# A change to a kernel

A Trainium2 kernel in raw Bass. Each change is traced through the code before it is run; then its result is given, and at the end why.

## The inputs

From the reference program:

~~~python
D_MODEL = 1024
BATCH = 1
SEQ = 512
DEPTH = 2
CHUNK = 64
EPS = 1e-6
HEAD_DIM = 64
H_A = D_MODEL // (2 * HEAD_DIM)
A_PREV_CHUNKS = 8
MAX_REL_DIST = 256
H_B = D_MODEL // (2 * HEAD_DIM)
H_B_KV = H_B // 4
B_WINDOW = 128
B_PREV_CHUNKS = B_WINDOW // CHUNK
ATTN_PROJ = 3 * H_A * HEAD_DIM + H_B * HEAD_DIM + 2 * H_B_KV * HEAD_DIM
D_INNER = 2 * D_MODEL
SSM_HEAD_DIM = 64
SSM_HEADS = D_INNER // SSM_HEAD_DIM
SSM_GROUPS = 4
SSM_STATE = 128
SSM_CONV = 4
SSD_CHUNK = 64
SSM_CONV_CH = D_INNER + 2 * SSM_GROUPS * SSM_STATE
SSM_PROJ = D_INNER + SSM_CONV_CH + SSM_HEADS
D_FF = ((8 * D_MODEL // 3 + 127) // 128) * 128
FFN_CONV = 3
N_A_LAYERS = DEPTH // 2
N_B_LAYERS = DEPTH - N_A_LAYERS
CONV_WIDTH = 31
DIFF_HEADS = 8
DIFF_HEAD_DIM = 64
DIFF_V_DIM = 2 * DIFF_HEAD_DIM
ROT_DIM = DIFF_HEAD_DIM // 4
ROPE_THETA = 500000.0
Q_BLOCK = 128
MEM_TOKENS = 256
MEM_HEADS = 4
MEM_HEAD_DIM = D_MODEL // MEM_HEADS
FFN_HIDDEN = -(-(8 * D_MODEL) // (3 * 256)) * 256
def setup_inputs(seed=0):
    out = dict(first_inputs(seed))
    for name, value in second_inputs(seed + 1).items():
        if name != "x":
            out[name + "_2"] = value
    return out
def setup_inputs(seed=0):
    import zlib
    import numpy as np
    out = dict(_drawn_inputs(seed))
    spreads = {}
    factors = {'q_norm_a': 7.153,
     'k_norm_a': 7.672,
     'q_norm_b': 5.0,
     'k_norm_b': 4.255,
     'ffn_conv_b': 3.245,
     'norm_mix_2': 5.823,
     'norm_mem_2': 8.0,
     'norm_ffn_2': 4.509,
     'norm_final_2': 25.63,
     'conv_b_pw1_2': 8.0,
     'conv_b_dw_2': 4.812,
     'conv_ln_g_2': 4.957,
     'conv_ln_b_2': 8.0,
     'conv_b_pw2_2': 5.491,
     'kv_norm_2': 6.828,
     'diff_lambda_q1_2': 3.634,
     'diff_lambda_k1_2': 7.067,
     'diff_lambda_k2_2': 7.846,
     'diff_subln_g_2': 170.124,
     'sinks': 64.0}
    for name, (base, spread) in spreads.items():
        noise = np.random.default_rng([zlib.crc32(name.encode()), seed]).standard_normal(out[name].shape)
        drawn = base * np.exp(spread * noise) if base else spread * noise
        out[name] = __import__('jax').numpy.asarray(drawn.astype(out[name].dtype))
    for name, factor in factors.items():
        out[name] = (out[name] * factor).astype(out[name].dtype)
    return out
~~~

## The kernel

This version passes the check below. Parts that the changes do not touch are left out, as marked.

~~~python
import math
from contextlib import ExitStack
import numpy as np
import concourse.bass as bass
from concourse import mybir
F32 = mybir.dt.float32
F32R = mybir.dt.float32r
BF16 = mybir.dt.bfloat16
I32 = mybir.dt.int32
ALU = mybir.AluOpType
ACT = mybir.ActivationFunctionType
AX_X = mybir.AxisListType.X
ds = bass.ds
P = 128
S = 512
D = 1024
KD = D // P
# ... lines 18 to 25 left out
M = 256
# ... lines 27 to 31 left out
BANKS = 4
# ... lines 33 to 35 left out
RING = 4
PROBS = 4
# ... lines 38 to 60 left out
NCST = sum(n for _, n in CONSTS)
# ... lines 62 to 69 left out
        self.slab0, self.chunk0 = slab0, chunk0
# ... lines 71 to 78 left out
        st = Stream(name, chunks, kc, slab, chunk)
# ... lines 80 to 104 left out
ALL = ("attn", "ffn0", "ssm", "ffn1", "conf", "mem0", "glu0", "diff", "mem1", "glu1", "final")
OF = {"attn": ("attn_in", "attn_out0", "attn_out1"), "ffn0": ("ffn_in0", "ffn_out0"), "ssm": ("ssm_in", "ssm_out"),
      "ffn1": ("ffn_in1", "ffn_out1"), "conf": ("pw1", "mem_k0", "mem_v0", "pw2"), "mem0": ("mem_q0", "mem_out0"),
      "glu0": ("glu_in0", "glu_out0"), "diff": ("diff_in", "mem_kv1", "diff_out"),
      "mem1": ("mem_q1", "mem_out1"), "glu1": ("glu_in1", "glu_out1"), "final": ()}
GAIN = {"attn": "norm_mix0", "ffn0": "norm_ffn0", "ssm": "norm_mix1", "ffn1": "norm_ffn1", "conf": "norm_mix2_0",
        "mem0": "norm_mem2_0", "glu0": "norm_ffn2_0", "diff": "kv_norm", "mem1": "norm_mem2_1",
        "glu1": "norm_ffn2_1", "final": "norm_final"}
def build(nc, A, out, stages=ALL):
# ... lines 114 to 116 left out
    with ExitStack() as ctx:
        sems = {}
        def sem(name):
            if name not in sems:
                sems[name] = ctx.enter_context(nc.semaphore(name))
            return sems[name]
        base = (nc.sbuf_base + 63) // 64 * 64
        cursor = [base]
        def sb(name, shape, dt=F32):
            t = nc.alloc_sbuf_tensor_at(name, list(shape), dt, offset=cursor[0])
            n = int(np.prod(shape[1:])) * (2 if dt == BF16 else 4)
            cursor[0] += (n + 31) // 32 * 32
            assert cursor[0] <= nc.sbuf_usable_end, (name, cursor[0] - nc.sbuf_usable_end)
            return t
# ... lines 131 to 147 left out
        acc = sb("acc", [P, S])
# ... lines 149 to 178 left out
        rel_t = sb("rel_t", [P, 8, 640])
# ... lines 180 to 182 left out
        cst = sb("cst", [P, NCST])
# ... lines 184 to 186 left out
        m_v = sb("m_v", [P, M // P, D])
        behind_m = cursor[0]
        cursor[0] = a_common
        d_q = sb("d_q", [P, KD, S])
        cursor[0] = behind_m
        d_k = sb("d_k", [P, RING, S])
# ... lines 193 to 199 stand in the diff
        lam_e = sb("lam_e", [P, 4])
        o_r = sb("o_r", [P, NT * KD])
        o_diag = a_pt_t
# ... lines 203 to 244 left out
        bank = [ctx.enter_context(nc.psum_tensor(f"bank{i}", [P, 512], F32)) for i in range(8)]
# ... lines 246 to 250 left out
        w_landed = [sem(f"w_landed{i}") for i in range(SLOTS)]
        w_split = sem("w_split")
        w_half = sem("w_half")
        w_used = sem("w_used")
        bank_free = sem("bank_free")
        const_first, const_in = sem("const_first"), sem("const_in")
        x_in = [sem(f"x_in{c}") for c in range(KD)]
        init_done = sem("init_done")
        x_sq, x_hi, x_lo, x_acc = (sem(n) for n in ("x_sq", "x_hi", "x_lo", "x_acc"))
        acc_zero = sem("acc_zero")
        nrm_sum, nrm_root, nrm_ready = (sem(n) for n in ("nrm_sum", "nrm_root", "nrm_ready"))
        dve_step = sem("dve_step")
        f_tap, f_conv, f_silu, f_prod, f_hi, f_lo = (sem(n) for n in ("f_tap", "f_conv", "f_silu", "f_prod", "f_hi", "f_lo"))
        out_ready, out_done = sem("out_ready"), sem("out_done")
        q_sq, q_sum, q_root, q_rec, q_bc, q_ready = (
            sem(n) for n in ("q_sq", "q_sum", "q_root", "q_rec", "q_bc", "q_ready"))
        b_score, b_max, b_exp, b_sink, b_turn, b_copied, b_pv, b_rec, b_otok, b_ot, b_oh, b_ol = (
            sem(n) for n in ("b_score", "b_max", "b_exp", "b_sink", "b_turn", "b_copied", "b_pv", "b_rec", "b_otok", "b_ot",
                             "b_oh", "b_ol"))
        v_turned, v_ready = sem("v_turned"), sem("v_ready")
        a_score, a_max, a_exp, a_prob, a_turn, a_pt, a_pv, a_oh, a_ol = (
            sem(n) for n in ("a_score", "a_max", "a_exp", "a_prob", "a_turn", "a_pt", "a_pv", "a_oh", "a_ol"))
        cst_in, cst_ready, sink_in, sink_ready, rel_done = (
            sem(n) for n in ("cst_in", "cst_ready", "sink_in", "sink_ready", "rel_done"))
        rel_in = [sem(f"rel_in{h}") for h in range(8)]
# ... lines 276 to 328 left out
        def released(k):
# ... lines 330 to 334 left out
            if kind == "values":
                return v_ready, 2 + VALUES.index(n) + 1
# ... lines 337 to 351 left out
        def mem_units():
            units, groups = [], []
            for h in range(KD // 2):
                first = len(units)
                for t in range(NT):
                    scores = [(m_q[:, 2 * h + k, t * P:(t + 1) * P], m_k[:, 2 * h + k, :], 0, M) for k in range(2)]
                    u = Unit(scores, M, 0.0625)
                    u.pv = [(m_v[:, kt, (2 * h + d) * P:(2 * h + d + 1) * P], kt, 2 * h + d, 0, P, t)
# ... lines 360 to 364 left out
        def diff_units():
            units, groups = [], []
            for h in range(KD):
                first = len(units)
                for t in range(NT):
                    nk = P * (t + 1)
                    for comp in range(2):
                        lo, hi = 64 * comp, 64 * comp + 64
                        u = Unit([(d_q[lo:hi, h, t * P:(t + 1) * P], d_k[lo:hi, h % RING, 0:nk], 0, nk),
                                  (ident_b[:], masks_b[:, 1, :], nk - P, P)], nk, 0.125)
                        u.pv = [(d_v[:, h % RING, kt * P:(kt + 1) * P], kt, h, 0, P, t) for kt in range(t + 1)]
# ... lines 376 to 378 left out
        UNITS["diff"] = diff_units()
# ... lines 380 to 404 left out
        def share_of(k):
            return s_ea0[:, k, :] if k < 2 else s_ea[:, k % 4, :]
# ... lines 407 to 416 stand in the diff
            sem(n) for n in ("c_gate", "c_sig", "c_dia", "c_pe", "c_step", "c_done", "c_out"))
        c_msum, c_mrow, c_cent, c_csq, c_vsum, c_rec, c_norm, c_silu = (
            sem(n) for n in ("c_msum", "c_mrow", "c_cent", "c_csq", "c_vsum", "c_rec", "c_norm", "c_silu"))
        s_padded, s_tap, s_conv, s_v, s_e, s_e0, s_tp, s_tokd, s_eld = (
            sem(n) for n in ("s_padded", "s_tap", "s_conv", "s_v", "s_e", "s_e0", "s_tp", "s_tokd", "s_eld"))
        s_made, s_taken, s_state, s_xw_d, s_xd_d, s_scaled = (sem(n) for n in ("s_made", "s_taken", "s_state", "s_xw_d", "s_xd_d", "s_scaled"))
        s_bc, s_exp, s_mask, s_dec, s_cp, s_m, s_y, s_yb, s_yz, s_sq, s_sum, s_root, s_rec, s_dia, s_spread, s_yn = (
            sem(n) for n in ("s_bc", "s_exp", "s_mask", "s_dec", "s_cp", "s_m", "s_y", "s_yb", "s_yz", "s_sq", "s_sum",
                             "s_root", "s_rec", "s_dia", "s_spread", "s_yn"))
        s_part = sem("s_part")
        s_yh, s_yl, s_zd, s_split, s_low = (sem(n) for n in ("s_yh", "s_yl", "s_zd", "s_split", "s_low"))
        block = ctx.enter_context(nc.Block())
        @block.sync
        def _(sp):
            def load_stream(st):
                w = A["w_" + st.name]
                def turn(i, chunks):
                    for j in range(chunks):
                        for t in range(st.per):
# ... lines 436 to 439 left out
                            src = w[ds(4 * i + j, 1), :, ks] if not isinstance(i, int) \
                                else w[4 * i + j:4 * i + j + 1, :, ks]
                            sp.dma_start(w_raw[:, slot, 0:st.width], src.rearrange("a p n -> (a p) n")) \
# ... lines 443 to 451 left out
        def _(pool):
# ... lines 453 to 457 left out
            pool.affine_select(out=ident[:], in_=ident[:], compare_op=ALU.not_equal, fill=1.0, base=0,
# ... lines 459 to 464 left out
            def attn_stream(st):
                for c in range(st.chunks):
                    if 3 <= c < 11:
                        pool.dma_start(rel_t[:, c - 3, :], A["rel_t"][c - 3]).then_inc(rel_in[c - 3], 16)
                    if 6 <= c < 14:
# ... lines 470 to 473 left out
                        pool.tensor_scalar(rel_t[:, h, :], rel_t[:, h, :], 8.0, None, ALU.mult).then_inc(rel_done, 1)
                        pool.wait_ge(rel_done, 2 * h + 1)
                        pool.tensor_tensor(rel_t[:, h, S:], rel_t[:, h, S:], masks_b[:, 0, :], ALU.add).then_inc(rel_done, 1)
# ... lines 477 to 539 left out
            def ssm_scan():
                for n in range(KI):
# ... lines 542 to 548 left out
                    for g, r in items:
                        if r == 3:
                            ssm_inputs(g)
                        elif r == 5:
                            ssm_values(g)
                        elif r == 7:
# ... lines 555 to 562 left out
        def _(pe):
# ... lines 564 to 566 left out
            def gemm(st, hi, lo, n, ready, after=None, peel=0, tail=0, start=0, stop=None, after_i=None):
                def chunk(c, j, i):
                    b = bank[(st.chunk0 + j) % BANKS][:, 0:n]
# ... lines 570 to 594 left out
            def v_turn(src, v, new, n, bnk):
                pe.wait_ge(bank_free, new)
                pe.wait_ge(v_ready, v + 1)
# ... lines 598 to 600 left out
            def attention(units, groups, peers=1, out=None):
# ... lines 602 to 621 left out
                def turn(m):
                    u = units[peers * (m + 1) - 1]
                    src = a_prob_t[:, peers * m % PROBS, :]
# ... lines 625 to 662 left out
            def attn():
                st, first, wo = ST["attn_in"], ST["attn_out0"], ST["attn_out1"]
                x0 = KD * nrm[0]
                def projections():
                    for c in range(18):
# ... lines 668 to 670 left out
                        pe.wait_ge(bank_free, BANKS + place - 1)
# ... lines 672 to 682 left out
                    for c in range(KD):
# ... lines 684 to 686 left out
                        pe.wait_ge(bank_free, BANKS + place - 1)
# ... lines 688 to 699 left out
                def feed(n):
                    for _ in range(n):
                        next(work, None)
# ... lines 703 to 707 left out
                def spread(c):
                    g, i = place_of(c)
                    pe.wait_ge(q_rec, 2 * g + 2)
                    pe.matmul(bank[7][:], heads[:, i * P:(i + 1) * P], acc[0:32, :], start=True, stop=True).then_inc(q_bc, 1)
                def values(c):
                    pe.wait_ge(bank_free, BANKS + st.chunk0 + c + 1)
# ... lines 714 to 727 left out
                def score(m):
# ... lines 729 to 734 left out
                    for half in range(2):
                        lo, hi = 64 * half, 64 * half + 64
                        q = b_q[lo:hi, pair - 4 if is_rel(m) else 4 + pair, t * P:(t + 1) * P]
                        k = b_k[lo:hi, pair - 4 if is_rel(m) else 4, k0:k0 + nk]
# ... lines 739 to 749 left out
                def outputs(m):
                    pair, t = m // NT, m % NT
                    k0, nk = keys_of(m)
                    if t == 0:
                        pe.wait_ge(v_ready, 2 + 1 + max(pair - 3, 0))
# ... lines 755 to 757 left out
                    for half in range(2):
# ... lines 759 to 761 left out
                        for kt in range(nk // P):
                            v0 = k0 + kt * P + 64 * half
                            mm = pe.matmul(bank[6][:, o:o + 64], b_pt[:, u % 4, kt * P:(kt + 1) * P], b_v[:, vs, v0:v0 + 64],
                                           start=(kt == 0), stop=(kt == nk // P - 1), skip_group_check=True)
                    mm.then_inc(b_pv, 1)
                for x in range(SLOT0):
                    feed(EARLY[x])
# ... lines 769 to 772 left out
                for m in range(BM + 2):
                    if m < BM:
                        score(m)
                    for f in range(3):
                        x = SLOT0 + 3 * m + f
                        feed(attn_fed(x) - attn_fed(x - 1))
# ... lines 779 to 787 left out
            def mem(l):
                gemm(ST[f"mem_q{l}"], xh, xl, S, x_ready(KD * nrm[0]), first_sum, peel=4)
                keep_clock(6)
                pe.wait_ge(bank_free, BANKS + ST[f"mem_q{l}"].chunk0 + KD)
                pe.wait_ge(v_ready, 2 + vt[0])
# ... lines 793 to 795 left out
            def diff():
                st, kv, wo = ST["diff_in"], ST["mem_kv1"], ST["diff_out"]
                units, _ = UNITS["diff"]
                x0 = KD * nrm[0]
                u0, t0, g0, v0 = au[0], at[0], ag[0], vt[0]
                def chunk(st, c, hi, lo, n, ready):
# ... lines 802 to 804 left out
                    pe.wait_ge(bank_free, BANKS + place - 1)
                    pe.wait_ge(w_split, SLOTS + st.slab0 + c + 1)
                    for k in range(KD):
# ... lines 808 to 811 left out
                        pe.matmul(b, wh, lo[:, k, 0:n], start=False, stop=False)
# ... lines 813 to 829 left out
                    for c in range(KD, 2 * KD):
                        yield from chunk(kv, c, m_hi, m_lo, M, lambda k: None)
                work = projections()
# ... lines 833 to 849 stand in the diff
                def score(m):
                    if m % NT == 0:
                        pe.wait_ge(r_done, 2 + 2 * (m // NT + 1))
# ... lines 853 to 861 left out
                def turn(m):
                    src = a_prob_t[:, 2 * m % PROBS, :]
# ... lines 864 to 866 left out
                    for kt in range(m % NT + 1):
                        mm = pe.transpose(bank[4][:, kt * P:(kt + 1) * P], src[:, kt * P:(kt + 1) * P], ident[:])
                    mm.then_inc(a_turn, 1)
                def outputs(m):
                    h = m // NT
                    if m % NT == 0:
                        pe.wait_ge(v_ready, 2 + v0 + h + 1)
# ... lines 874 to 892 left out
                def turn_memory(c):
                    v = v0 + c
                    if c == KD:
                        pe.wait_ge(o_raw, KD)
                    pe.wait_ge(bank_free, BANKS + kv.chunk0 + c + 1)
                    pe.wait_ge(v_ready, v + 1)
                    src = d_turn[:, c % 2 * M:(c % 2 + 1) * M]
                    for t in range(M // P):
                        mm = pe.transpose(bank[5 + c % 2][:, t * P:(t + 1) * P], src[:, t * P:(t + 1) * P], ident[:])
                    mm.then_inc(v_turned, 1)
# ... lines 903 to 913 stand in the diff
                    if m < DM:
                        score(m)
# ... lines 916 to 928 stand in the diff
                        out(s - 2)
                    feed(n)
                feed(8 * 4 * KD)
                work = memory_values()
                for c in range(KD, 2 * KD):
                    feed(8)
# ... lines 935 to 947 left out
                pe.wait_ge(bank_free, BANKS + wo.chunk0)
                gemm(wo, oh, ol, S, lambda k: pe.wait_ge(a_ol, g0 + k + 1))
            def conf():
                st, mk, mv = ST["pw1"], ST["mem_k0"], ST["mem_v0"]
                x0, g0 = KD * nrm[0], ag[0]
                def chunk(st, c, hi, lo, n, ready):
                    place = st.chunk0 + c
                    b = bank[place % BANKS][:, 0:n]
# ... lines 956 to 958 left out
                    for k in range(KD):
# ... lines 960 to 963 left out
                        pe.matmul(b, wh, lo[:, k, 0:n], start=False, stop=False)
# ... lines 965 to 968 left out
                def values(half):
                    pe.wait_ge(bank_free, mv.chunk0 + 2 * half + 2)
                    for pair in range(KD // 2):
                        o = mv.slab0 + 4 * half + pair
                        pe.wait_ge(w_split, SLOTS + o + 1)
                        for t in range(M // P):
                            b = bank[(mv.chunk0 + 2 * half + t) % BANKS]
# ... lines 976 to 993 left out
                def feed(n):
                    for _ in range(n):
                        next(work, None)
# ... lines 997 to 999 left out
                def conv(p):
                    pe.wait_ge(bank_free, BANKS + st.chunk0 + 2 * p + 2)
# ... lines 1002 to 1021 left out
                for p in range(1, KD):
# ... lines 1023 to 1028 left out
                    elif p == KD - 2:
                        feed(KD)
                mean(KD - 3)
                feed(6 * KD)
                mean(KD - 2)
                feed(2 * KD)
                mean(KD - 1)
                for c in range(KD):
                    feed(1)
# ... lines 1038 to 1040 left out
                feed(2 * KD)
                gemm(ST["pw2"], oh, ol, S, lambda k: pe.wait_ge(a_ol, g0 + k + 1))
                ag[0] += KD
            def ssm():
                st = ST["ssm_in"]
                of = lambda t: slice(t * P, (t + 1) * P)
                def item(g, r):
# ... lines 1048 to 1053 left out
                    if r < 4 or r == 5:
                        src = s_xbc[:, 8 + 4 * g + r] if r < 4 else s_xbc[:, g]
                        for t in range(NT):
                            mm = pe.transpose(b[:, of(t)], src[:, of(t)], ident[:])
                    elif r == 4:
# ... lines 1059 to 1066 left out
                def after(c, j):
# ... lines 1068 to 1070 left out
                    if c == 31:
                        pe.wait_ge(s_v, 1)
                        for n, src in enumerate((s_dt[:, 0, :], s_acs, s_dt[:, 1, :])):
                            for t in range(NT):
                                pe.transpose(bank[4][:, (NT * n + t) * SSMH:(NT * n + t + 1) * SSMH], src[:, of(t)],
# ... lines 1076 to 1078 left out
                    if c == 26:
                        pe.wait_ge(bank_free, BANKS + st.chunk0 + 24)
# ... lines 1081 to 1110 left out
                def heads_out(f):
# ... lines 1112 to 1120 left out
                    for t in range(NT):
                        for half in range(2):
                            k, lo = 2 * f + half, 64 * half
# ... lines 1124 to 1126 left out
                        for half in range(2 if t else 0):
                            k, lo = 2 * f + half, 64 * half
# ... lines 1129 to 1145 left out
                pe.wait_ge(bank_free, BANKS + st.chunk0 + st.chunks)
# ... lines 1147 to 1169 left out
            def x_ready(base):
                return lambda k: pe.wait_ge(x_lo, base + k + 1)
            def norm_sum():
                nrm[0] += 1
                pe.wait_ge(x_acc, KD * nrm[0])
                pe.matmul(NORM_BANK[:], ones[:], acc[:], start=True, stop=True).then_inc(nrm_sum, 1)
# ... lines 1176 to 1184 left out
            for s in stages:
                if s == "attn":
                    attn()
                elif s.startswith("mem"):
                    mem(int(s[3]))
                elif s == "diff":
                    diff()
                elif s == "conf":
                    conf()
                elif s == "ssm":
                    ssm()
                elif s.startswith("ffn"):
                    ffn("ffn_in" + s[3], "ffn_out" + s[3])
                elif s.startswith("glu"):
                    ffn("glu_in" + s[3], "glu_out" + s[3])
                elif s == "final":
                    norm_sum()
        @block.vector
        def _(dve):
# ... lines 1204 to 1211 left out
            def add_square(k, j):
                dve.wait_ge(x_sq, k + 1)
                dve.wait_ge(x_acc, k)
                dve.tensor_tensor(acc[:], acc[:], sq[:, j % 2, :], ALU.add).then_inc(x_acc, 1)
            def zero_acc():
                if nrm[0]:
                    dve.wait_ge(nrm_sum, nrm[0])
                dve.memset(acc[:], 0.0).then_inc(acc_zero, 1)
# ... lines 1220 to 1225 left out
            def residual(st, gain, bias=None):
                zero_acc()
                k0 = KD * nrm[0]
                def chunk(c, j, i):
                    b = bank[(st.chunk0 + j) % BANKS]
# ... lines 1231 to 1235 left out
                    dve.wait_ge(bank_free, BANKS + st.chunk0 + c + 1)
# ... lines 1237 to 1243 left out
            def attention(units, groups, peers=1, out=None, lam=None):
# ... lines 1245 to 1248 left out
                for s_ in range(U + 6):
# ... lines 1250 to 1265 left out
                    if 0 <= r < U:
# ... lines 1267 to 1274 left out
                        elif r % 2 == 0:
                            step(dve.tensor_scalar(pr, pr, a_stat[:, 4, cs], None, ALU.mult))
                        else:
                            step(dve.tensor_scalar(a_stat[:, 4, cs], a_stat[:, 4, cs], lam, None, ALU.mult))
# ... lines 1279 to 1292 left out
            def mem(l, s):
                q = ST[f"mem_q{l}"]
                norm_recip()
                def query(c, j, i):
                    dve.wait_ge(w_used, SLOTS + q.slab0 + c + 1)
                    dve.tensor_tensor(row(m_q, c), bank[(q.chunk0 + j) % BANKS][:], rstd[:], ALU.mult)\
                        .then_inc(bank_free, 1)
                each(dve, KD, query)
                attention(*UNITS["mem"])
                residual(ST[f"mem_out{l}"], new_x(nxt[s]))
            def diff(s):
                st, kv = ST["diff_in"], ST["mem_kv1"]
# ... lines 1305 to 1311 stand in the diff
                c3 = float(np.float32(two_pi - c1 - c2))
# ... lines 1313 to 1319 stand in the diff
                    step(dve.tensor_scalar(turns, turns, magic, None, ALU.subtract))
                    for part in (c1, c2, c3):
                        step(dve.scalar_tensor_tensor(ang, turns, -part, ang, ALU.mult, ALU.add))
                    dve.tensor_scalar(ang, ang, 3.1415925, -3.1415925, ALU.min, ALU.max).then_inc(tab_red, 1)
                def tables():
                    dve.wait_ge(tab_sin, 2)
                    step(dve.tensor_tensor(turns, turns, turns, ALU.mult))
                    dve.tensor_scalar(cosine[:], turns, -2.0, 1.0, ALU.mult, ALU.add).then_inc(tab_done, 1)
# ... lines 1328 to 1335 left out
                def evict(c):
                    if c < 3 * KD:
# ... lines 1338 to 1340 left out
                        if c % 3 == 2:
                            if h:
                                dve.wait_ge(v_turned, v0 + h)
                            dst = d_turn
                        else:
                            dst = d_q[:, h, :] if c % 3 else d_k[:, h % RING, :]
# ... lines 1347 to 1353 left out
                    else:
                        dve.wait_ge(v_turned, v0 + c if c == KD else v0 + c - 1)
# ... lines 1356 to 1358 left out
                    while done[0] < min(diff_fed(m, f) // KD, 4 * KD):
                        evict(done[0])
                        done[0] += 1
# ... lines 1362 to 1370 stand in the diff
                    dve.tensor_tensor(dst, dst, c_rope, ALU.add).then_inc(r_done, 1)
                def peak(m):
                    for n in (2 * m, 2 * m + 1):
# ... lines 1374 to 1378 left out
                def weigh(m):
# ... lines 1380 to 1388 left out
                    step(dve.tensor_scalar(a_stat[:, 4, nx], a_stat[:, 4, nx], lam, None, ALU.mult))
                    dve.scalar_tensor_tensor(first, second, a_stat[:, 4, nx], first, ALU.mult, ALU.add)\
                        .then_inc(a_prob, 1)
                def raw(g):
                    dve.wait_ge(a_pv, t0 + NT * (g + 1))
                    dve.tensor_copy(d_q[:, g, :], bank[5][:]).then_inc(o_raw, 1)
# ... lines 1395 to 1400 left out
                def normed(g):
                    dve.wait_ge(o_bc, g + 1)
                    dve.scalar_tensor_tensor(d_q[:, g, :], d_q[:, g, :], col("subln"), bank[4 + 3 * (g % 2)][:],
                                             ALU.mult, ALU.mult).then_inc(o_new, 1)
                def lower(g):
# ... lines 1406 to 1411 stand in the diff
                    dve.scalar_tensor_tensor(ol[:, c, :], xt[:, c, :], col("norm_mix2_1", c),
                                             oh[:, c, :].bitcast(F32), ALU.mult, ALU.subtract).then_inc(y_lo, 1)
                angles()
# ... lines 1415 to 1420 stand in the diff
                rope(0, 1)
                done[0] = 3
# ... lines 1423 to 1457 left out
            def ssm(s):
# ... lines 1459 to 1461 left out
                def steps_in():
                    dve.wait_ge(w_used, SLOTS + st.slab0 + SSM_FIRST)
                    dve.wait_ge(bank_free, BANKS + st.chunk0 + SSM_FIRST - 1)
                    dve.tensor_tensor(t(0), bank[(st.chunk0 + SSM_FIRST - 1) % BANKS][0:32, :], rstd[0:32, :], ALU.mult)\
                        .then_inc(bank_free, 1)
                    dve.wait_ge(bank_free, BANKS + st.chunk0 + SSM_FIRST)
# ... lines 1468 to 1492 left out
                def halves():
# ... lines 1494 to 1496 left out
                    for lo in (32, 96):
                        dve.tensor_tensor(s_pair[lo:lo + 32, :], s_acs, s_pair[0:32, :].bitcast(F32), ALU.subtract)\
# ... lines 1499 to 1506 left out
                def taps(c, j, i):
                    b = bank[(st.chunk0 + j) % BANKS]
# ... lines 1509 to 1517 left out
                def gate(c, j, i):
# ... lines 1519 to 1521 left out
                    dve.tensor_tensor(row(s_z, c - SSM_FIRST), bank[(st.chunk0 + j) % BANKS][:], rstd[:], ALU.mult)\
# ... lines 1523 to 1597 left out
            def conf(s):
# ... lines 1599 to 1609 left out
                def entered(p):
                    dve.wait_ge(c_sig, p + 1)
                    dve.wait_ge(bank_free, BANKS + st.chunk0 + 2 * p + 1)
# ... lines 1613 to 1615 left out
                    dve.scalar_tensor_tensor(c_u[:, p % 4, CONVW - 1:], c_a[:, p % 2, :], col("pw1_b", 2 * p),
                                             bank[(st.chunk0 + 2 * p + 1) % BANKS][:], ALU.add, ALU.mult).then_inc(bank_free, 1)
                taken = [0]
                at_tap = {}
                def tap(p, n):
                    if n == 0:
                        dve.wait_ge(c_pe, p + 1)
                        dve.wait_ge(bank_free, BANKS + st.chunk0 + 2 * p + 2)
# ... lines 1624 to 1634 left out
                def key(c):
                    dve.wait_ge(w_used, SLOTS + mk.slab0 + c + 1)
                    dve.tensor_copy(m_k[:, c, :], bank[(mk.chunk0 + c) % BANKS][:, 0:M]).then_inc(bank_free, 1)
# ... lines 1638 to 1684 left out
            def attn(s):
# ... lines 1686 to 1775 left out
            def ffn(si, so, s, conv):
# ... lines 1777 to 1782 left out
                def pairs(i, jj):
# ... lines 1784 to 1796 left out
                    dve.wait_ge(bank_free, BANKS + st.chunk0 + 2 * p + 2)
# ... lines 1798 to 1808 left out
            dve.sem_inc(bank_free, BANKS)
            dve.sem_inc(w_split, SLOTS)
            dve.sem_inc(w_used, SLOTS)
            dve.sem_inc(v_ready, 2)
            dve.sem_inc(r_done, 2)
# ... lines 1814 to 1822 left out
            if set(stages) & {"attn", "diff", "ssm"}:
                dve.wait_ge(cst_in, 16)
                dve.tensor_copy(masks_b[:], cst[:, 0:3 * P].rearrange("p (a n) -> p a n", a=3)).then_inc(cst_ready, 1)
                dve.tensor_copy(pick[:], cst[:, 3 * P:3 * P + 64]).then_inc(cst_ready, 1)
                dve.tensor_copy(heads[:].rearrange("p (a n) -> p a n", n=64),
                                ident[0:32, 0:8].unsqueeze(2).broadcast_to([32, 8, 64])).then_inc(cst_ready, 1)
                dve.tensor_copy(alibi_b[:], cst[:, 3 * P + 64:].rearrange("p (a n) -> p a n", a=8)).then_inc(cst_ready, 1)
                dve.wait_ge(cst_ready, 5)
            nconv = 0
            for s in stages:
                if s == "attn":
                    attn(s)
                elif s.startswith("mem"):
                    mem(int(s[3]), s)
                elif s == "diff":
                    diff(s)
                elif s == "conf":
                    conf(s)
                elif s == "ssm":
                    ssm(s)
                elif s.startswith("ffn"):
                    ffn("ffn_in" + s[3], "ffn_out" + s[3], s, ("ffn_w" + s[3], "ffn_b" + s[3], nconv))
                    nconv += 1
                elif s.startswith("glu"):
                    ffn("glu_in" + s[3], "glu_out" + s[3], s, None)
                elif s == "final":
# ... lines 1849 to 1853 left out
        def _(act):
# ... lines 1855 to 1877 left out
            def residual(st, gain):
                k0 = KD * nrm[0]
                def chunk(c, j, i):
                    next_half(st, j, i)
                    act.wait_ge(bank_free, BANKS + st.chunk0 + c + 1)
# ... lines 1883 to 1928 left out
            a_aux = sem("a_aux")
# ... lines 1930 to 1936 left out
            def diff(s):
                st, kv = ST["diff_in"], ST["mem_kv1"]
                units, _ = UNITS["diff"]
                u0, t0, g0, v0 = au[0], at[0], ag[0], vt[0]
# ... lines 1941 to 1947 stand in the diff
                    o = st.slab0 + turned[0]
                    half(o, o % SLOTS, o // SLOTS + 1)
                    turned[0] += 1
# ... lines 1951 to 1956 stand in the diff
                def powers(m):
                    for n in (2 * m, 2 * m + 1):
# ... lines 1959 to 1971 left out
                def square(g):
# ... lines 1973 to 1975 left out
                    act.activation(sq[:, 0, :], d_q[:, g, :], ACT.Square).then_inc(o_sq, 1)
                def memory_value(c):
                    act.wait_ge(v_turned, v0 + c + 1)
                    act.activation(m_v[:, :, ds((c - KD) * P, P)],
                                   bank[5 + c % 2][:, 0:M].rearrange("p (a n) -> p a n", n=P), ACT.Copy)\
                        .then_inc(v_ready, 1)
                def upper(g):
                    act.wait_ge(o_new, g + 1)
                    act.activation(oh[:, g, :], d_q[:, g, :], ACT.Copy, scale=1.0 - LAMBDA_INIT)\
# ... lines 1985 to 1989 left out
                next_slab()
                norm_root()
# ... lines 1992 to 1999 stand in the diff
                        powers(m)
                    slabs_fed(m, 1)
# ... lines 2002 to 2004 left out
                        value(h)
                    slabs_fed(m, 2)
# ... lines 2007 to 2012 stand in the diff
                for c in range(KD, 2 * KD):
                    next_slab()
# ... lines 2015 to 2031 left out
            def ssm(s):
# ... lines 2033 to 2037 left out
                def taps(c, j, i):
                    b = bank[(st.chunk0 + j) % BANKS]
# ... lines 2040 to 2045 left out
                def decay_sums():
# ... lines 2047 to 2051 left out
                    for lo in (0, 64):
                        act.activation(s_pair[lo:lo + 32, :], s_acs, ACT.Copy).then_inc(s_split, 1)
                    for lo in range(0, P, 32):
                        act.activation(s_one[lo:lo + 32, :], ident[lo:lo + 32, lo:lo + 32], ACT.Copy).then_inc(s_split, 1)
                def gate(c, j, i):
# ... lines 2057 to 2061 left out
                    act.wait_ge(bank_free, BANKS + st.chunk0 + c + 1)
# ... lines 2063 to 2077 left out
                def taken(g, r):
# ... lines 2079 to 2085 left out
                    src = item_bank(g, r)[:]
                    if r < 4:
                        dst, src = s_xt[g % 2][:, :, r * P:(r + 1) * P], src.rearrange("p (a n) -> p a n", n=P)
                    else:
                        dst = {4: s_cb[g % 2][:], 5: s_xbc[:, g, :], 6: s_st[g % 2][:, 0, :]}[r]
                    act.activation(dst, src, ACT.Copy).then_inc(s_taken, 1)
# ... lines 2092 to 2132 left out
            def conf(s):
# ... lines 2134 to 2146 left out
                def gate(p):
                    act.wait_ge(c_gate, p + 1)
                    b = bank[(st.chunk0 + 2 * p + 1) % BANKS]
# ... lines 2150 to 2203 left out
            def attn(s):
# ... lines 2205 to 2210 left out
                def square(c):
                    n = NORMED.index(c)
                    g, i = place_of(c)
                    act.wait_ge(bank_free, BANKS + st.chunk0 + c + 1)
# ... lines 2215 to 2219 left out
                def rooted(g):
# ... lines 2221 to 2223 left out
                    act.activation(acc[0:32, :], bank[7][0:32, :], ACT.Sqrt, scale=1.0 / 64, bias=eps[0:32, 0:1])\
                        .then_inc(q_root, 1)
                def value(c):
                    act.wait_ge(v_turned, VALUES.index(c) + 1)
                    act.activation(b_v[:, value_slot(c), :], bank[7][:], ACT.Copy).then_inc(v_ready, 1)
# ... lines 2229 to 2291 left out
            def ffn(si, so, s, conv):
                norm_root()
                if s == "ffn1":
                    act.dma_start(m_in[:], A["memt"]).then_inc(m_landed, 16)
                f0 = ffns[0]
                ffns[0] += KF
                with act.Fori(0, KF // 2) as i:
                    for jj in range(2):
                        p = i * 2 + jj
                        next_half(ST[si], 2 * jj, i)
                        act.wait_ge(bank_free, BANKS + ST[si].chunk0 + 2 * p + 1)
# ... lines 2303 to 2318 left out
            if set(stages) & {"attn", "diff", "ssm"}:
                act.dma_start(cst[:], A["cst"]).then_inc(cst_in, 16)
            if "attn" in stages:
                act.dma_start(sink_c[:], A["sinks"].rearrange("(a n) -> a n", a=1).broadcast_to([P, 8]))\
# ... lines 2323 to 2330 left out
            for s in stages:
                if s == "attn":
                    attn(s)
                elif s.startswith("mem"):
                    mem(int(s[3]), s)
                elif s == "diff":
                    diff(s)
                elif s == "conf":
                    conf(s)
                elif s == "ssm":
                    ssm(s)
                elif s.startswith("ffn"):
                    ffn("ffn_in" + s[3], "ffn_out" + s[3], s, ("ffn_w" + s[3], "ffn_b" + s[3], k))
                    k += 1
                elif s.startswith("glu"):
                    ffn("glu_in" + s[3], "glu_out" + s[3], s, None)
                elif s == "final":
# ... lines 2348 to 2352 left out
def pack(w):
    k, n = w.shape
    if k % (SLAB * P) and k > SLAB * P:
        w = np.concatenate([w, np.zeros((-k % (SLAB * P), n), w.dtype)], 0)
# ... lines 2357 to 2360 left out
    return np.ascontiguousarray(w.reshape(k // (4 * P), 4, P, n // S, S).transpose(3, 0, 2, 1, 4)).reshape(-1, P, 4 * S)
def fcol(v):
    return np.ascontiguousarray(np.asarray(v).reshape(-1, P).T)
# ... lines 2364 to 2370 stand in the diff
    causal = np.where(m > p, MASKED, 0.0)
    decay = np.where(m < p, MASKED, 0.0)
    heads = (p // 64 + 30 == np.arange(64)[None, :]) * 1.0
    m = np.arange(256)[None, :]
    gone = ((p < 64) & (m >= 192)) | ((p >= 64) & (m < 64))
    alibi = [np.where(gone, MASKED, -8.0 * 2.0 ** -(h + 1) * np.abs(p - m + P)) for h in range(8)]
# ... lines 2377 to 2389 stand in the diff
    parts = [kb, qb[:, 0:P], vb, qb[:, P:]]
    for pair in range(4):
# ... lines 2392 to 2394 left out
def layout(I):
    A = {}
    A["cst"] = constants()
    reach = np.maximum(np.arange(640)[None, :] - np.arange(P)[:, None] - 256, 0)
    A["rel_t"] = np.ascontiguousarray(np.asarray(I["relpos_table"])[0][:, ::-1][:, reach])
    A["sinks"] = np.ascontiguousarray(np.asarray(I["sinks"][0]).reshape(2, 4).T.reshape(-1))
# ... lines 2401 to 2405 left out
    A["memt"] = np.ascontiguousarray(np.asarray(I["mem_2"])[0].T.reshape(KD, P, M).transpose(1, 0, 2))
# ... lines 2407 to 2414 left out
                                          heads(I["w_v_shared_2"])], 2).reshape(D, 3 * D))
    A["w_diff_out"] = pack(I["diff_w_o_2"][0])
# ... lines 2417 to 2423 stand in the diff
    A["w_ssm_in"] = pack(np.concatenate([bc, xs, dt, np.zeros((D, P - SSMH), np.float32), z], 1))
    A["w_ssm_out"] = pack(I["ssm_w_out"][0])
# ... lines 2426 to 2431 left out
    on_heads = lambda v: np.concatenate([v, np.zeros(P - SSMH, np.float32)])[:, None]
# ... lines 2433 to 2458 left out
    full = np.zeros((P, NCOL), np.float32)
# ... lines 2460 to 2467 left out
    A = layout({name: np.asarray(value) for name, value in inputs.items()})
# ... lines 2469 to 2475 left out
~~~

## The check

Each version is built for the chip and then run in the instruction-level simulator with its race detector on. The run must end, and the outputs must be finite and agree with the reference within bounds. A version can fail by a data race, a semaphore race, a deadlock, NaN or inf, wrong values, a read of memory that it has not written, or a refusal by the build. The simulator fills memory that was never written with NaN and refuses most reads of bytes that still belong to an earlier tile. The race detector takes semaphore waits and drains, with what follows from them, as order. Queue order serves between TensorE's matmuls and transposes, except in the row-tile case below; on another engine it does not order a compute instruction's write after an earlier compute instruction's read, whatever the distance. It also counts as data races, when nothing orders them, two engines on one PSUM bank and 32-partition quadrant, reads included; two matmuls from different row tiles of one tiling mode into one bank and quadrant; and two Pool instructions in which different Q7 cores both read or both write the same 16 partitions, the cores being counted from each operand's start partition. A wait on an engine's compute instruction covers its earlier compute instructions. Most reads of SBUF or PSUM bytes last written under another tensor's name are refused, padding included.

## Change 1, to the kernel above

~~~diff
--- before.py
+++ after.py
@@ -193,7 +193,7 @@
         d_v = sb("d_v", [P, RING, S])
         cosine = sb("cosine", [P, S])
         sine = sb("sine", [P, S])
-        rot = sb("rot", [P, P])
+        d_rot = m_v[:, :, 0:S]
         freq = sb("freq", [P, 1])
         lam_v = d_q[:, 0, 0:256].rearrange("p (a n) -> p a n", a=4)
         lam_t = d_q[:, 1, 0:128].rearrange("p (a n) -> p a n", a=2)
@@ -407,10 +407,11 @@
         def conv_bank(p):
             return bank[4 + p % 3]
         m_landed, m_half, m_split = sem("m_landed"), sem("m_half"), sem("m_split")
-        r_rot, r_t, r_c, r_done = sem("r_rot"), sem("r_t"), sem("r_c"), sem("r_done")
+        r_rot, r_t, r_c, r_done = [sem("r_rot0"), sem("r_rot1")], sem("r_t"), sem("r_c"), sem("r_done")
         y_hi, y_lo = sem("y_hi"), sem("y_lo")
-        tab_in, tab_pos, tab_red, tab_sin, tab_done = (sem(n) for n in ("tab_in", "tab_pos", "tab_red", "tab_sin", "tab_done"))
+        tab_in, tab_red, tab_sin, tab_done = (sem(n) for n in ("tab_in", "tab_red", "tab_sin", "tab_done"))
         lam_in, lam_sum, lam_exp = sem("lam_in"), sem("lam_sum"), sem("lam_exp")
+        r_clear = sem("r_clear")
         o_dia, o_bc = sem("o_dia"), sem("o_bc")
         o_raw, o_sq, o_sum, o_root, o_new = (sem(n) for n in ("o_raw", "o_sq", "o_sum", "o_root", "o_new"))
         c_gate, c_sig, c_dia, c_pe, c_step, c_done, c_out = (
@@ -833,17 +834,10 @@
                 def feed(n):
                     for _ in range(n):
                         next(work, None)
-                def turn_rope(h, query):
-                    pe.wait_ge(bank_free, BANKS + st.chunk0 + 3 * h + query + 1)
-                    if query:
-                        pe.wait_ge(r_t, 2 * h + 1)
-                    elif h:
-                        pe.wait_ge(v_ready, 2 + v0 + h)
-                    src = d_q[:, h, :] if query else d_k[:, h % RING, :]
-                    pe.matmul(bank[6][:], rot[:], src, start=True, stop=True).then_inc(r_rot, 1)
                 def turn_value(h):
                     pe.wait_ge(bank_free, BANKS + st.chunk0 + 3 * h + 3)
-                    pe.wait_ge(r_t, 2 * h + 2)
+                    if h:
+                        pe.wait_ge(v_ready, 2 + v0 + h)
                     for t in range(NT):
                         mm = pe.transpose(bank[6][:, t * P:(t + 1) * P], d_turn[:, t * P:(t + 1) * P], ident[:])
                     mm.then_inc(v_turned, 1)
@@ -903,11 +897,7 @@
                 feed(8)
                 norm_sum()
                 feed(12)
-                pe.wait_ge(tab_done, 1)
-                turn_rope(0, 0)
-                feed(6)
-                turn_rope(0, 1)
-                feed(2)
+                feed(8)
                 for m in range(DM + 2):
                     i, s = m % NT, m // NT + 1
                     n = diff_fed(m, 1) - diff_fed(m, 0)
@@ -916,13 +906,9 @@
                     feed(n)
                     if i == 0 and s <= KD:
                         turn_value(s - 1)
-                    if i == 1 and s < KD:
-                        turn_rope(s, 0)
                     if 1 <= m <= DM:
                         turn(m - 1)
                     feed(n)
-                    if i == 2 and s < KD:
-                        turn_rope(s, 1)
                     if m >= 2:
                         outputs(m - 2)
                     if i == 3 and 2 <= s <= KD:
@@ -1305,7 +1291,7 @@
                 units, _ = UNITS["diff"]
                 u0, t0, g0, v0 = au[0], at[0], ag[0], vt[0]
                 lam = lam_e[:, 3:4]
-                c_rope = acc[:]
+                c_rope = bank[6][:]
                 two_pi = 2.0 * math.pi
                 c1 = 6.28125
                 c2 = float(np.float32(np.round((two_pi - c1) * 2 ** 21) / 2 ** 21))
@@ -1313,7 +1299,7 @@
                 magic = 1.5 * 2 ** 23
                 ang, turns = d_t[:, 0, :], d_t[:, 1, :]
                 def angles():
-                    dve.wait_ge(tab_in, 48)
+                    dve.wait_ge(tab_in, 32)
                     step(dve.tensor_copy(ang, pos_i))
                     step(dve.tensor_scalar(ang, ang, freq[:, 0:1], None, ALU.mult))
                     step(dve.tensor_scalar(turns, ang, 1.0 / two_pi, magic, ALU.mult, ALU.add))
@@ -1362,9 +1348,11 @@
                 def rope(h, query):
                     n = 2 * h + query
                     dst = d_q[:, h, :] if query else d_k[:, h % RING, :]
-                    dve.wait_ge(r_rot, n + 1)
+                    dve.wait_ge(r_rot[query], 64 * (h + 1))
+                    if h:
+                        dve.wait_ge(v_ready, 2 + v0 + h)
                     dve.wait_ge(r_done, 2 + n)
-                    dve.tensor_tensor(c_rope, bank[6][:], sine[:], ALU.mult).then_inc(r_t, 1)
+                    dve.tensor_tensor(c_rope, d_rot[:, n % 2, :], sine[:], ALU.mult).then_inc(r_t, 1)
                     dve.tensor_tensor(dst, dst, cosine[:], ALU.mult).then_inc(r_c, 1)
                     dve.wait_ge(r_c, n + 1)
                     dve.wait_ge(r_t, n + 1)
@@ -1406,6 +1394,7 @@
                     dve.wait_ge(a_oh, g0 + g + 1)
                     dve.scalar_tensor_tensor(ol[:, g, :], d_q[:, g, :], 1.0 - LAMBDA_INIT, oh[:, g, :].bitcast(F32),
                                              ALU.mult, ALU.subtract).then_inc(a_ol, 1)
+                dve.memset(d_rot, 0.0).then_inc(r_clear, 1)
                 mixing()
                 for c in range(KD):
                     dve.wait_ge(y_hi, c + 1)
@@ -1415,6 +1404,7 @@
                 norm_recip()
                 evict(0)
                 tables()
+                dve.wait_ge(tab_done, 1)
                 evict(1)
                 rope(0, 0)
                 evict(2)
@@ -1941,7 +1931,6 @@
                 ang, turns = d_t[:, 0, :], d_t[:, 1, :]
                 act.dma_start(pos_i, A["pos"].broadcast_to([P, S])).then_inc(tab_in, 16)
                 act.dma_start(freq[:], A["freq"]).then_inc(tab_in, 16)
-                act.dma_start(rot[:], A["rot"]).then_inc(tab_in, 16)
                 act.dma_start(d_q[:, 0, 0:256], A["lam"].broadcast_to([P, 256])).then_inc(lam_in, 16)
                 turned = [LEAD]
                 def next_slab():
@@ -1951,6 +1940,17 @@
                 def slabs_fed(m, f):
                     while turned[0] <= 4 * KD and diff_fed(m, f) >= KD * (turned[0] - LEAD) + 6:
                         next_slab()
+                def swap_halves(h, query):
+                    n = 2 * h + query
+                    act.wait_ge(bank_free, BANKS + st.chunk0 + 3 * h + query + 1)
+                    if n >= 2:
+                        act.wait_ge(r_t, n - 1)
+                    else:
+                        act.wait_ge(r_clear, 1)
+                    src = d_q[:, h, :] if query else d_k[:, h % RING, :]
+                    for lo in (0, 8, 64, 72):
+                        other = lo ^ 8
+                        act.dma_start(d_rot[lo:lo + 8, n % 2, :], src[other:other + 8, :]).then_inc(r_rot[query], 16)
                 def value(h):
                     act.wait_ge(v_turned, v0 + h + 1)
                     act.activation(d_v[:, h % RING, :], bank[6][:], ACT.Copy).then_inc(v_ready, 1)
@@ -1992,8 +1992,10 @@
                 act.wait_ge(tab_red, 1)
                 act.activation(sine[:], ang, ACT.Sin).then_inc(tab_sin, 1)
                 act.activation(turns, ang, ACT.Sin, scale=0.5).then_inc(tab_sin, 1)
+                swap_halves(0, 0)
                 next_slab()
                 next_slab()
+                swap_halves(0, 1)
                 for m in range(DM + 2):
                     i, h = m % NT, m // NT
                     if m < DM:
@@ -2007,6 +2009,8 @@
                     if i == 2 and h >= 1:
                         square(h - 1)
                     slabs_fed(m, 3)
+                    if i < 2 and h + 1 < KD:
+                        swap_halves(h + 1, i)
                 while turned[0] < 4 * KD + 1:
                     next_slab()
                 square(KD - 1)
@@ -2364,7 +2368,7 @@
 def interleave(w, half):
     k = w.shape[0]
     return np.ascontiguousarray(w.reshape(k, 2, half // P, P).transpose(0, 2, 1, 3)).reshape(k, 2 * half)
-EXTRA = {"ssm": ("cst",), "attn": ("cst", "rel_t", "sinks"), "conf": ("memt",), "diff": ("memt", "cst", "pos", "freq", "rot", "lam")}
+EXTRA = {"ssm": ("cst",), "attn": ("cst", "rel_t", "sinks"), "conf": ("memt",), "diff": ("memt", "cst", "pos", "freq", "lam")}
 def constants():
     p, m = np.arange(P)[:, None], np.arange(P)[None, :]
     chunk = np.where((p < 64) & (m >= 64), MASKED, 0.0)
@@ -2377,13 +2381,11 @@
     return np.concatenate([chunk, causal, decay, heads] + alibi, 1).astype(np.float32)
 def rotary():
     freq = np.zeros((P, 1), np.float32)
-    rot = np.zeros((P, P), np.float32)
     for base in (0, 64):
         for i in range(8):
-            freq[base + i] = freq[base + 8 + i] = 500000.0 ** (-i / 8)
-            rot[base + 8 + i, base + i] = -1.0
-            rot[base + i, base + 8 + i] = 1.0
-    return freq, rot
+            freq[base + 8 + i] = 500000.0 ** (-i / 8)
+            freq[base + i] = -freq[base + 8 + i]
+    return freq
 def attn_in_cols(w):
     qa, ka, va, qb, kb, vb = np.split(w, [512, 1024, 1536, 2048, 2176], axis=1)
     qb = qb.reshape(-1, 2, 4, 64).transpose(0, 2, 1, 3).reshape(-1, 512)
@@ -2417,7 +2419,7 @@
     A["pos"] = np.ascontiguousarray(I["positions_2"])
     A["lam"] = np.stack([I["diff_lambda_q1_2"][0], I["diff_lambda_k1_2"][0], I["diff_lambda_q2_2"][0],
                          I["diff_lambda_k2_2"][0]]).reshape(1, 256)
-    A["freq"], A["rot"] = rotary()
+    A["freq"] = rotary()
     A["w_pw1"] = pack(interleave(I["conv_w_pw1_2"][0], D))
     A["w_pw2"] = pack(I["conv_w_pw2_2"][0])
     z, xs, bc, dt = np.split(I["ssm_w_in"][0], [DIN, 2 * DIN, 2 * DIN + 2 * NGRP * NSTATE], axis=1)
~~~

### Trace

**Step 1. Hunks in order.**
- SBUF: `rot` [P,P] goes. `d_rot = m_v[:, :, 0:S]` is a view [128, 2, 512] of the F32 `m_v` [128, 2, 1024].
- Semaphores: `r_rot` becomes a pair, `tab_pos` goes, `r_clear` is new.
- PE: `turn_rope` and its three call sites go. `turn_value` waits on `v_ready` instead of `r_t`. Early feeds are regrouped and `tab_done` is no longer waited on.
- DVE: `c_rope` moves from `acc` to `bank[6]`, `tab_in` is 32, `rope` reads `d_rot` with new waits, a memset of `d_rot` is added, and so is a `tab_done` wait.
- ACT: the `rot` DMA goes. `swap_halves` has four 8-row DMAs, called twice before the loop and at i = 0, 1 inside it.
- Host: `rot` goes, and `freq` carries the sign.

**Step 2. Arithmetic.** Before, `rot[base+8+i, base+i] = -1` gave out[base+i] = -src[base+8+i], and out[base+8+i] = src[base+i]. Now lo = 0 copies rows 8..15 to 0..7, lo = 8 copies 0..7 to 8..15, and lo = 64, 72 do the same in the upper half. `freq[base+i]` is negative, so the sine is negated on those rows. The product is the same. Cosine is 1 - 2 sin²(a/2), which is even. The magic rounding and the symmetric clamp accept a negative angle. Other rows have freq 0, sine 0 and `d_rot` 0, so they are unchanged.

**Step 3. Are all bytes of `d_rot` written before the first read?** The memset covers both slots. ACT waits `r_clear` ≥ 1 for n = 0 and n = 1 before its DMAs, and DVE waits for those DMAs before reading. That chain also orders the DVE memset before the DVE read. The name written and read is `m_v` throughout.

**Step 4. Other users of `m_v`.** mem0 reads it on PE. The DVE memset is issued in diff, after mem0's residual and glu0, whose outputs DVE takes from PE. Later `memory_value` overwrites `m_v` on ACT after `v_turned`. `turn_memory(8)` waits `o_raw` ≥ 8 first, and `raw(7)` waits for head 7's value products, whose scores needed `r_done` ≥ 18. All 16 ropes, and thus all swap DMAs, are finished. Two slices of width 512 end inside the 1024 rows. Whether `d_t` or `pos_i` share bytes with `m_v` is in lines left out. `d_q` restarts at `a_common`, and its overlap with `m_v` also depends on left-out lines 184 to 186; 16 KiB is the size that a query buffer in front would have.

**Step 5. DMA counts.** A swap adds 4 × 16 = 64 to `r_rot[query]`. For h = 0 the wait is 64, for h = 3 it is 256, for h = 7 it is 512. Could head h+1's swap add to the same semaphore before DVE's wait for head h passes? Its n is 2h+2 and it waits `r_t` ≥ 2h+1, which only rope 2h's first product gives, after its own `r_rot` wait. Increments of different heads cannot mix. Within one head all four full counts are needed, so shared use is sound under the Trainium skill's DMA page, where only the full increment means that the data has landed.

**Step 6. Slot reuse.** Slot n%2 is rewritten by swap n after `r_t` ≥ n-1, the product of rope n-2. For n = 2 that is `r_t` ≥ 1; for n = 15 it is 14. The write follows the last read.

**Step 7. DMA source.** `bank_free` ≥ BANKS + chunk0 + 3h + query + 1 means that evict(3h+query) has written `d_k` (c%3 = 0) or `d_q` (c%3 = 1). The in-place cosine product comes after DVE's `r_rot` wait, so the DMA has read the old values. The later ring write to `d_k` slot h%4 comes after that as well. The lambda DMA into `d_q[:, 0]` is consumed in `mixing()` before evict(1).

**Step 8. Bank 6, the riskiest move.** DVE now writes and reads it, PE's `turn_value` writes it, ACT's `value` reads it.
- rope(0,0), rope(0,1): PE's `turn_value(0)` comes at m = 0 after `score(0)`, which waits `r_done` ≥ 4. Each `r_done` increment of a rope is on the add that reads bank 6. PE follows DVE.
- rope(1,0): DVE waits `v_ready` ≥ 2 + v0 + 1, so `value(0)` on ACT has finished, and so has PE's transpose.
- `turn_value(1)` at m = 4: `score(4)` waits `r_done` ≥ 6, both ropes of head 1.
- Last: `turn_value(7)` at m = 28 after `r_done` ≥ 18.
- `turn_memory(9)` takes bank 6 after `o_raw` ≥ 8.

Between two ropes, `r_done` ≥ 2 + n orders the overwrite after the earlier read, and the add waits `r_t` and `r_c` ≥ n+1. Before rope(0,0), DVE has taken diff chunks 0 and 1 from PE, which covers earlier PE work. What the omitted PE lines around 813 to 829 do with bank 6 is not visible; the old rope matmul used the same bank.

**Step 9. Operand rules.** The product has two SBUF inputs, both starting at partition 0, and an fp32 PSUM output. The add has one PSUM input. Both are legal. The DMAs touch SBUF only, keep partitions in dim 0 and have contiguous rows.

**Step 10. Waits that left with `turn_rope`.** `tab_done` moved to DVE before rope(0,0), which orders the cosine write before its read; `tables()` already waits `tab_sin` ≥ 2 for the sine. `tab_in` has two DMAs, 32. `turn_value` still waits for evict(3h+2), which filled `d_turn`, and for `value(h-1)`. PE's feeds before the loop are 8 + 12 + 8 = 28, as before. `acc` is simply no longer touched.

**Step 11. Can ACT block a cycle?** Start: swap(0,0) waits evict(0), which needs slab 0 (already within LEAD) and the reciprocal after `norm_root`, issued earlier. DVE then does evict(1), and rope(0,0) needs only swap(0,0). ACT splits two slabs and waits evict(1), which DVE did before rope(0,0). rope(0,1) follows.

Loop: at the end of ACT's m = 4h it waits evict(3h+3), at the end of m = 4h+1 evict(3h+4). `value(h)` stands earlier in m = 4h, so rope(h+1,0)'s `v_ready` can be met. The old PE code waited for the same evictions at m = 4h+1 and 4h+2, before `outputs`. PE can reach those feeds with `powers` only through 4h and 4h+1, which ACT has issued. DVE could close a cycle only if an eviction stood behind `weigh(4h+1)` or `weigh(4h+2)` respectively; that order is in left-out lines 1423 to 1457, and `diff_fed` is left out too. With 28 feeds at the start and about seven per m, chunk 3 (32 feeds) falls in m = 0 and chunk 4 (40 feeds) near the end of m = 1 or the start of m = 2, so the margin looks adequate. Slabs run LEAD ahead of the feeds.

**Step 12. Weighing.** No printed line gives a race, an unwritten read or a wrong sign. The riskiest new access is DVE's use of bank 6, closed against PE by `score`'s `pe.wait_ge(r_done, 2 + 2 * (m // NT + 1))` and against ACT by `dve.wait_ge(v_ready, 2 + v0 + h)`. The remaining risks are a stall of ACT at the swap waits and an unseen overlay on `m_v`. The forecast is a pass.

Verdict before the run: it passes the check (chance of passing: 77 in 100).

### Result

The version passed the check. It also gave the right result on a Trainium2 chip.

## Why change 1 passed

A near version failed with a semaphore race:

~~~text
SemaphoreRace: DVE (I-15881) waits for semaphore $181 r_rot >= 64, which can be met by Activation (I-20527) (incremented it to 16), Activation (I-20528) (incremented it to 32), Activation (I-20529) (incremented it to 48), Activation (I-20530) (incremented it to 64) and also by Activation (I-20530) (incremented it to 64), Activation (I-20539) (incremented it to 80), Activation (I-20540) (incremented it to 96), Activation (I-20541) (incremented it to 112): on hardware the wait may pass after either.
~~~

From that version to this one:

~~~diff
--- before.py
+++ after.py
@@ -408,7 +408,7 @@
             return bank[4 + p % 3]
         m_landed, m_half, m_split = sem("m_landed"), sem("m_half"), sem("m_split")
-        r_rot, r_t, r_c, r_done = sem("r_rot"), sem("r_t"), sem("r_c"), sem("r_done")
+        r_rot, r_t, r_c, r_done = [sem("r_rot0"), sem("r_rot1")], sem("r_t"), sem("r_c"), sem("r_done")
         y_hi, y_lo = sem("y_hi"), sem("y_lo")
-        tab_in, tab_pos, tab_red, tab_sin, tab_done = (sem(n) for n in ("tab_in", "tab_pos", "tab_red", "tab_sin", "tab_done"))
+        tab_in, tab_red, tab_sin, tab_done = (sem(n) for n in ("tab_in", "tab_red", "tab_sin", "tab_done"))
         lam_in, lam_sum, lam_exp = sem("lam_in"), sem("lam_sum"), sem("lam_exp")
         r_clear = sem("r_clear")
@@ -1349,5 +1349,5 @@
                     n = 2 * h + query
                     dst = d_q[:, h, :] if query else d_k[:, h % RING, :]
-                    dve.wait_ge(r_rot, 64 * (n + 1))
+                    dve.wait_ge(r_rot[query], 64 * (h + 1))
                     if h:
                         dve.wait_ge(v_ready, 2 + v0 + h)
@@ -1951,5 +1951,5 @@
                     for lo in (0, 8, 64, 72):
                         other = lo ^ 8
-                        act.dma_start(d_rot[lo:lo + 8, n % 2, :], src[other:other + 8, :]).then_inc(r_rot, 16)
+                        act.dma_start(d_rot[lo:lo + 8, n % 2, :], src[other:other + 8, :]).then_inc(r_rot[query], 16)
                 def value(h):
                     act.wait_ge(v_turned, v0 + h + 1)
~~~

`swap_halves(0, 0)` and `swap_halves(0, 1)` can be in flight together. The second waits only for `evict(1)` and `r_clear`, and DVE issues `evict(1)` before `rope(0, 0)`. Each swap adds 4 × 16 = 64.

In the near version both added to one `r_rot`, so DVE's wait for 64 could be met partly by later increments. The message shows that: I-20530 reaches 64, while I-20539 to I-20541 carry the count to 80, 96 and 112. The latter are the first three DMAs of `swap_halves(0, 1)`, the next instructions on ACT that add to `r_rot`. The Trainium skill's DMA page gives the hazard: two DMAs in flight on one semaphore can fill each other's count before the data has landed.

Here `.then_inc(r_rot[query], 16)` gives keys and queries a semaphore each, and `dve.wait_ge(r_rot[query], 64 * (h + 1))` waits on its own. Within one semaphore, head h+1's swap has n = 2h+2+query and is held by `act.wait_ge(r_t, n - 1)`. Only the product of rope 2h+query meets that, and it is issued after the wait for all 64 of head h. The four DMAs of one swap share a count safely, because all four full counts are required. Bank 6 stays ordered by `r_done` in `score` and by `v_ready` in `rope`.

The trace in hindsight. The forecast was right. Step 5 decided it: it closed reuse across heads through `r_t`, but never asked why the key and query counts must be separate, which is what the near version broke. Step 1 miscounts: `turn_rope` had four call sites, two before the loop and two inside it, not three; nothing later rests on that count. Steps 4 and 11 rested partly on left-out lines: the overlay of `m_v` with `d_q` or `d_t`, the figure of "about seven per m", and DVE's eviction order. The pass settles both doubts for the check, and the chip run gave the right result. Step 8 left bank 6's use in omitted PE lines open; the check reported no conflict there.

To carry over. When a compute step is replaced by DMAs that count on one semaphore, check whether the next group is ordered after the wait for the current group, or after the increments that this wait counts; if it is ordered after neither, each group that may be in flight needs its own semaphore, unless the wait requires the full counts of all of them.
